# A change to a kernel

A Trainium2 kernel in raw Bass. Each change is traced through the code before it is run; then its result is given, and at the end why.

## The inputs

From the reference program:

~~~python
D_MODEL = 1024
BATCH = 1
SEQ = 256
DEPTH = 2
HEAD_DIM = 64
ROPE_THETA = 10000.0
A_Q_HEADS = 8
A_KV_HEADS = 2
A_WINDOW = 128
A_BLOCK = 128
B_Q_HEADS = 8
B_Q_RANK = 256
B_IDX_HEADS = 8
B_IDX_DIM = HEAD_DIM
B_TOPK_MAX = 256
B_QBLOCK = 128
C_HEADS = 16
C_BLOCK = 256
C_TOPK = 3
C_QCHUNK = 16
D_FF = 4 * D_MODEL
N_EVEN = (DEPTH + 1) // 2
N_ODD = DEPTH // 2
DN_ALPHA = (2 * DEPTH) ** 0.25
DN_BETA = (8 * DEPTH) ** -0.25
LN_EPS = 1e-5
RMS_EPS = 1e-6
AB_WIDTHS = (A_Q_HEADS * HEAD_DIM, A_KV_HEADS * HEAD_DIM, A_KV_HEADS * HEAD_DIM,
             B_Q_RANK, HEAD_DIM, HEAD_DIM, B_IDX_DIM, B_IDX_HEADS)
AB_IN_WIDTH = sum(AB_WIDTHS)
AB_MIX_WIDTH = (A_Q_HEADS + B_Q_HEADS) * HEAD_DIM
C_WIDTH = C_HEADS * HEAD_DIM
GRID_W = 64
NUM_MIXERS = 2
MIX_WIDTH = D_MODEL
A_HEADS = MIX_WIDTH // HEAD_DIM
A_WIN_ROWS = 8
A_WIN_COLS = 16
B_Q_HEADS_2 = MIX_WIDTH // HEAD_DIM
B_KV_HEADS = 4
B_QBLK = 128
ROPE_SECTION = HEAD_DIM // 2
PLE_DIM = 256
NORM_EPS = 1e-6
def setup_inputs(seed=0):
    out = dict(first_inputs(seed))
    for name, value in second_inputs(seed + 1).items():
        if name != "x":
            out[name + "_2"] = value
    return out
def setup_inputs(seed=0):
    import zlib
    import numpy as np
    out = dict(_drawn_inputs(seed))
    spreads = {}
    factors = {'ab_q_norm': 8.0,
     'ab_sinks': 8.0,
     'norm_g_2': 3.835,
     'a_rpb_2': 6.535,
     'b_q_norm_2': 8.0,
     'b_k_norm_2': 8.0,
     'ple_norm_g_2': 4.694}
    for name, (base, spread) in spreads.items():
        noise = np.random.default_rng([zlib.crc32(name.encode()), seed]).standard_normal(out[name].shape)
        drawn = base * np.exp(spread * noise) if base else spread * noise
        out[name] = __import__('jax').numpy.asarray(drawn.astype(out[name].dtype))
    for name, factor in factors.items():
        out[name] = (out[name] * factor).astype(out[name].dtype)
    return out
~~~

## The kernel

This version passes the check below. Parts that the changes do not touch are left out, as marked.

~~~python
from contextlib import ExitStack
import numpy as np
import concourse.bass as bass
from concourse import mybir
F32 = mybir.dt.float32
F32R = mybir.dt.float32r
BF16 = mybir.dt.bfloat16
I32 = mybir.dt.int32
U32 = mybir.dt.uint32
ALU = mybir.AluOpType
ACT = mybir.ActivationFunctionType
AX = mybir.AxisListType.X
P = 128
S = 256
T = S // P
D = 1024
KD = D // P
HD = 64
# ... lines 19 to 28 left out
TWO_PI = 2 * np.pi
C1 = 6.28125
C2 = float(np.float32(np.round((TWO_PI - C1) * 2 ** 20) / 2 ** 20))
C3 = float(np.float32(TWO_PI - C1 - C2))
ROUND = 1.5 * 2 ** 23
RSQRT_MAGIC = float(0x5F3759DF)
TILE = 2048
ADA_ORDER = ((0, 0), (0, 1), (0, 2), (1, 0), (1, 1), (1, 2), (2, 0), (2, 1), (3, 0), (3, 1), (2, 2), (3, 2))
LATE = {(3, 0), (3, 1)}
# ... lines 38 to 43 stand in the diff
_at = 0
for _name, _n in (("ident", P), ("ones", 1), ("sel", 2), ("axcos", T * HD), ("axsin", T * HD), ("near", GRID),
                  ("causal", P), ("window", P), ("invf", HD), ("sign", HD)):
# ... lines 47 to 49 left out
N_KEPT = CONST["causal"][0]
# ... lines 51 to 80 left out
def make_plan(R):
    plan, tiles = [], []
    count = {"split": 0, "ada": 0, "sums": 0, "product": 0, "job": 0, "rows": 0, "cut": 0, "pair": 0, "index": 0, "gated": 0, "ssq": 0, "high": 0, "x": 0, "half": 0}
# ... lines 84 to 89 left out
    def tick(name, n=1):
        count[name] += n
        return count[name]
    def rows():
        return tick("rows")
    def add(kind, **k):
        plan.append({"kind": kind, **k})
        return plan[-1]
    def banks(pairs=None):
        if pairs is None:
            b = 2 * (pair[0] % 2)
            pair[0] += 1
            pairs = (b, b + 1)
# ... lines 103 to 109 left out
    def job(kind, pairs=None, **k):
        return add(kind, banks=banks(pairs), job=tick("job"), **k)
    def linear(w, c0, width, kc, lhs, end, between=None):
        return linears([(w, c0, width, kc, lhs, end)], between)[0]
    def opened(w, c0, width, kc, lhs, end, pairs=None):
        held = []
        step = min(4, kc)
        v = w.rearrange("(k p) n -> p k n", p=P)
        def emit(h, ahead=None):
            if h == 0:
                held.extend(banks(pairs))
            n = tile(v[:, h * step:(h + 1) * step, c0:c0 + width], step, width, "split")
            last = h == kc // step - 1
            it = add("tokens", tile=n, kc=step, width=width, lhs=lhs, off=h * step, banks=held, first=h == 0, last=last,
                     cut=cuts[lhs][h], enter=h == 0, half=tick("half"), ahead_by=ahead)
            if last:
                it["end"] = end
            return it
        return emit
# ... lines 129 to 139 left out
                n = tile(v[:, h * step:(h + 1) * step, c0:c0 + width], step, width, "split")
# ... lines 141 to 151 left out
    def split_rows(src, chunks, dst, wait, affine=None, halves=(0, 1), turned=None, after=None, pairs=None):
        for half in halves:
            a = 4 * half
            n = min(4, chunks - a)
            nb = (n + 1) // 2
            if turned:
                it = turned[half]
                plan.append(it)
                it["kind"] = "turn_split"
            else:
                it = job("turn_split", pairs if chunks <= 4 else (4 + 2 * half, 5 + 2 * half), src=src, a=a, n=n, dst=dst,
                         wait=wait, affine=affine)
            if src == "x" and updated:
                it["updated"] = updated[half]
            it["banks"] = it["banks"][:nb]
            if nb == 1:
                uses[it["banks"][0][0] + 1] -= 1
            it["after"] = after or []
            it["high"] = tick("high")
            place = it["banks"][0][0] % 4
            it["emptied"] = cut_of.get(place, 0)
            tick("cut", nb)
            cut_of[place] = count["cut"]
            cuts[dst] = (count["cut"] if a == 0 else cuts[dst][0], count["cut"])
    def gate_row(s, pairs=None):
        how, value = ada_end[s, 2]
        it = job("gate_row", pairs, s=s, how=how, after=value)
        summed[2] = it["job"]
        return it
    def turn(cols, slots, after, wait=0, shared=0, bank=7, engine="act"):
        return add("turn", cols=cols, slots=slots, after=after, wait=wait, shared=shared, engine=engine, banks=banks((bank,)), job=tick("job"))
    def turn_all(cols, slot, after, wait, places):
        got = []
        for i, b in enumerate(places):
            got.append(turn(cols[2 * i:2 * i + 2], (slot + 2 * i, slot + 2 * i + 1), after, wait, bank=b))
# ... lines 187 to 189 left out
    def attention(spec):
# ... lines 191 to 193 left out
        def scores(p, turned, pairs=(2, 3)):
            mode, two = spec[2 * p][0], [i[1:] for i in spec[2 * p:2 * p + 2]]
# ... lines 196 to 198 left out
        def values(p, after=()):
# ... lines 200 to 205 left out
    def ada_tiles(n, bank=None):
        first = count["ada"]
        tick("ada", n)
        for i in range(first, first + n):
            (s, part), k = ADA_ORDER[i // 4], i % 4
            w = R["ada_w"][s // 2, s % 2].rearrange("(k p) n -> p k n", p=P)
            view = w[:, 2 * k:2 * k + 2, part * D:(part + 1) * D]
            if (s, part) in BY_MATMUL:
                tile(view, 2, D, "product")
                if k == 0:
                    ada_bank[s, part] = banks((bank,))[0]
                it = add("ada_product", n=tiles[-1]["n"], s=s, part=part, k=2 * k, banks=[ada_bank[s, part]])
                if k == 3:
                    end = add("ada_rows", s=s, part=part, banks=[ada_bank[s, part]], products=it["n"] + 1, after=summed.get(part))
                    ada_end[s, part] = ("rows", evicted(end))
            else:
                tile(view, 2, D, "sums")
                it = add("ada_sum", n=tiles[-1]["n"], s=s, part=part, k=2 * k, after=summed.get(part) if k == 0 and (s, part) not in LATE else None)
                if k == 3:
                    ada_end[s, part] = ("sums", 2 * (it["n"] + 1))
    def columns(s, part, pairs=None):
# ... lines 227 to 230 left out
        it = add("columns", s=s, part=part, how=how, after=value, banks=bk[:1], job=tick("job"))
# ... lines 232 to 246 left out
                    n = tile(w1[:, :, c0:c0 + 256], KD, 256, "split")
# ... lines 248 to 260 left out
                    t = tile(w2[:, k0:k0 + 4, n * 512:(n + 1) * 512], 4, 512, "split")
# ... lines 262 to 281 left out
    def norm_ln(s):
        it = add("ln", s=s)
        it["rows"] = tick("rows", 2)
        return it["rows"]
    def turned_rows(wait, s):
        split_rows("xhat", KD, "ht", wait, ("affine", s))
        next(i for i in plan if i["kind"] == "ln" and i["s"] == s - 1)["cut"] = count["cut"]
    def norm_rms(i):
        add("rms", ssq=count["ssq"], i=i)
    def x_rows(gain, half):
# ... lines 292 to 305 stand in the diff
    low = opened(w, 512, 512, KD, "ht", ("tok", 512, 1.0, 512), (0, 1))
    aq = opened(w, 0, 512, KD, "ht", ("tok", 0, -SCALE, 512), (2, 3))
    keys = opened(w, 1024, 200, KD, "ht", ("tok", 1024, 1.0, 200), (0, 1))
    low(0)
    ada_tiles(1, 7)
    low = low(1)
    ada_tiles(1)
    tick("ssq", T)
    add("low_rank", rows=rows(), after=evicted(low), ssq=count["ssq"])
    cq_rows = count["rows"]
    add("rope", what=[(512, 2, 2304, HD)], rows=rows(), after=evicted(low))
    ak_rows = count["rows"]
    aq(0)
    ada_tiles(1)
# ... lines 320 to 332 left out
    scores, probs, values = attention([("window", h // 2, h % 2, 4 + h // 4, 640 + HD * (h // 4), h) for h in range(8)]
                                      + [("sparse", 8 + h // 2, h % 2, 6, 1088, 8 + h) for h in range(8)])
# ... lines 335 to 392 left out
    scores, probs, values = attention([("causal", h // 2, h % 2, 8 + h // 2, 2048 + HD * h, h) for h in range(16)])
# ... lines 394 to 397 left out
    def turn_pair(p, items, wait):
        turned[p] = turn([P * p, D + P * p], (p, 8 + p), evicted(*items), wait)
# ... lines 400 to 451 left out
    def stream_rows():
        add("resid", s=3)
        tick("ssq", 4)
    def out_rows(i, steps, col):
        w = R[("a" if i == 0 else "b") + "_w_out_2"][0]
        y = [opened(w, n * 512, 512, KD, "ht", ("y_rms", n), (2 * n, 2 * n + 1)) for n in range(2)]
        def split(half):
            split_rows("o", KD, "ht", 0, halves=(half,), after=("gated", gated(half, col)["n"]))
        steps(y, split)
        for n in range(2):
            it = y[n](1)
            updated[n] = ("bank", evicted(it))
# ... lines 464 to 480 stand in the diff
    w = R["a_w_in_2"][0]
    q, k, v = ([opened(w, c0 + j * 512, 512, KD, "ht", ("tok", c0 + j * 512, (0, 0), 512), None if j == 0 and c0 < 2 * D else (0, 1))
                for j in range(2)] for c0 in (0, D, 2 * D))
    g = [opened(w, 3 * D + j * 512, 512, KD, "ht", ("silu", 3 * D + j * 512, (0, 1), 512, j), (0, 1)) for j in range(2)]
    scores, probs, values = attention([("near", h // 2, h % 2, 8 + h // 2, 2048 + HD * h, h) for h in range(16)])
# ... lines 486 to 493 left out
    bias_rows = count["rows"]
# ... lines 495 to 544 left out
    scores, probs, values = attention([("full", h // 2, h % 2, 8 + h // 4, 1280 + HD * (h // 4), h) for h in range(16)])
# ... lines 546 to 568 left out
    def after_full(y, split):
        split(0)
# ... lines 571 to 576 left out
        split(1)
    out_rows(1, after_full, 1536)
    add("final", ssq=count["ssq"], rows=tick("rows", 2))
    ordered = [i for i in plan if i["kind"] not in ("ada_sum", "ada_product", "ada_rows", "affine", "columns")]
    for it, after in zip(ordered, ordered[1:]):
        if "tile" in it:
            late = after["kind"] in ("turn_split", "ln", "index")
# ... lines 584 to 591 stand in the diff
            order.append(split[t["n"] + 2])
    for i, t in enumerate(tiles):
        t["turn"] = i
    held, filled = [None] * RAW_SLOTS, [0] * RAW_SLOTS
    for t in order:
        slot = min(range(RAW_SLOTS), key=lambda i: (held[i]["turn"] if held[i] else -1, i))
        filled[slot] += 1
# ... lines 599 to 605 stand in the diff
        def sb(name, shape, dt=F32):
            return ctx.enter_context(nc.sbuf_tensor(name, shape, dt))
        def sem(name):
            return ctx.enter_context(nc.semaphore(name))
        x = sb("x", [P, T, D])
        u = sb("u", [P, T, D])
        ht_hi = sb("ht_hi", [P, KD, S], F32R)
        ht_lo = sb("ht_lo", [P, KD, S], F32R)
        plt_hi = sb("plt_hi", [P, 2, S], F32R)
        plt_lo = sb("plt_lo", [P, 2, S], F32R)
        tok = sb("tok", [P, T, 4 * D])
        qkt = sb("qkt", [P, 16, S])
# ... lines 618 to 621 left out
        probs = sb("probs", [P, 2, 2, T, S])
        probs_t = sb("probs_t", [P, 2, 4, P])
        biased = sb("biased", [P, 2, T, S])
        tmp_a = sb("tmp_a", [P, 512])
# ... lines 626 to 631 left out
        pos_i = sb("pos_i", [P, T], I32)
        pos_f = sb("pos_f", [P, T])
        cosr = sb("cosr", [P, T, HD])
        sinr = sb("sinr", [P, T, HD])
# ... lines 636 to 650 left out
        maskb = sb("maskb", [P, 3, P], BF16)
        smask = sb("smask", [P, T, S], BF16)
        def over(owner, offset, name, shape, dt=F32):
            return nc.alloc_sbuf_tensor_at(name, shape, dt, offset=nc.lookup_mloc(owner).addr + offset)
        w_lo = over(raw, 0, "w_lo", [P, RAW_SLOTS, TILE], F32R)
        hid_hi = over(tok, 0, "hid_hi", [P, 2, KD, S], F32R)
        hid_lo = over(tok, 2 * KD * S * 4, "hid_lo", [P, 2, KD, S], F32R)
        g_row = over(near_bias, 0, "g_row", [P, D])
        b_row = over(near_bias, 4 * D, "b_row", [P, D])
        ada_sum = over(near_bias, 12 * D, "ada_sum", [P, 3, D])
        late_sum = over(qkt, 0, "late_sum", [P, 2, D])
        gate_row = over(near_bias, 8 * D, "gate_row", [P, D])
        score = over(plt_hi, 0, "score", [P, T, S])
        near_rev = over(qkt, 0, "near_rev", [P, 48, GRID])
        rpb_rows = over(qkt, 12 * D, "rpb_rows", [16, 7, 128])
        rpb_in_rows = over(probs_t, 0, "rpb_in_rows", [16, 7, 31])
        vec_rows = over(qkt, 4 * D, "vec_rows", [P, 2, P])
        early_consts = over(qkt, 8 * D, "early_consts", [P, N_CONST - N_KEPT])
        ax = over(near_bias, 8 * D, "ax", [P, 2, 2, T, HD])
# ... lines 670 to 676 stand in the diff
        bank = [ctx.enter_context(nc.psum_tensor(f"bank{b}", [P, 512], F32)) for b in range(8)]
        raw_in = [sem(f"raw_in{i}") for i in range(RAW_SLOTS)]
        const_in = sem("const_in")
# ... lines 680 to 683 left out
        p_in = [sem(f"p_in{i}") for i in range(2)]
        misc_in = sem("misc_in")
        rpb_in = sem("rpb_in")
# ... lines 687 to 692 stand in the diff
        tile_done = sem("tile_done")
        half_done = sem("half_done")
        sums_done = sem("sums_done")
        product_done = sem("product_done")
        job_done = sem("job_done")
        bank_free = [sem(f"bank_free{b}") for b in range(8)]
# ... lines 699 to 711 left out
        angle_ready = sem("angle_ready")
        sin_ready = sem("sin_ready")
# ... lines 714 to 718 left out
        head_out = sem("head_out")
# ... lines 720 to 726 left out
        def const(name):
            a, b = CONST[name]
            return consts[:, a:b] if b <= N_KEPT else early_consts[:, a - N_KEPT:b - N_KEPT]
        ident = const("ident")
# ... lines 731 to 733 left out
        def split_parts(n):
            t = split[n]
            size = t["kc"] * t["cols"]
            return w_hi[:, n % HIGH_SLOTS, 0:size], w_lo[:, t["slot"], 0:size]
        def views(n):
            return [v.rearrange("p (k n) -> p k n", k=split[n]["kc"]) for v in split_parts(n)]
        def source(it, t, c):
# ... lines 741 to 750 stand in the diff
            else:
                engine.wait_ge(tile_done, it["tile"] + 1)
        def rope_products(ops, q, ta, tb, nh, cos, sin, groups, half):
# ... lines 754 to 771 left out
        def turned_view(mode, p2):
            n = P * len(turned_blocks(mode))
# ... lines 774 to 776 left out
        def _(sp):
            sp.dma_start(consts[:, :], R["consts"][:, 0:N_KEPT]).then_inc(const_in, 16)
            ada_rows = R["ada_b"].rearrange("l s (j p) -> (l s j) p", p=P)
            ln_rows = [R[n].rearrange("l s (j p) -> (l s j) p", p=P) for n in ("ln_g", "ln_b")]
            sp.dma_start(vec_rows[0:96, 0, :], ada_rows).then_inc(vec_in, 16)
            sp.dma_start(vec_rows[96:104, 0, :], R["c"].rearrange("b (j p) -> (b j) p", p=P)).then_inc(vec_in, 16)
            sp.dma_start(vec_rows[0:32, 1, :], ln_rows[0]).then_inc(vec_in, 16)
            sp.dma_start(vec_rows[32:64, 1, :], ln_rows[1]).then_inc(vec_in, 16)
            for name, a, n in (("norm_g_2", 64, 16), ("ple_norm_g_2", 80, 16), ("ab_q_norm", 96, 2)):
# ... lines 786 to 794 stand in the diff
                    if old["kind"] == "split":
                        sp.wait_ge(tile_done, old["n"] + 1)
                    elif old["kind"] == "sums":
                        sp.wait_ge(sums_done, 2 * (old["n"] + 1))
                    else:
                        sp.wait_ge(product_done, old["n"] + 1)
                dst = raw_tile(t).rearrange("p (k n) -> p k n", k=t["kc"])
                sp.dma_start(dst, t["view"]).then_inc(raw_in[t["slot"]], 16)
            for t in range(T):
                sp.wait_ge(rows_ready, plan[-1]["rows"] - T + t + 1)
                sp.dma_start(out[0, t * P:(t + 1) * P, :], u[:, t, :]).then_inc(out_done, 16)
            sp.wait_ge(out_done, 16 * T)
        @block.gpsimd
        def _(pool):
            norms = [i for i in plan if i["kind"] == "ln"]
            tables = [i["rows"] for i in plan if i["kind"] == "bias_table"]
            def bias_rows():
                nc.gpsimd.memset(rpb_rows[:, :, :], 0.0).then_inc(pool_step, 1)
                pool.dma_start(rpb_in_rows[:, :, :], R["a_rpb_2"][0, :, 4:11, :]).then_inc(rpb_in, 16)
# ... lines 814 to 818 left out
                for half in range(2):
                    pool.dma_start(toeplitz[half, :, :, :], rpb_rows[:, 1 - half:7 - half, :]).then_inc(pad_out, 16)
                pool.wait_ge(pad_out, 32)
                for i, part in enumerate((1, 0)):
                    if i:
                        pool.wait_ge(rows_ready, tables[0])
                    for half in range(2):
                        pool.dma_start(
                            near_rev[half * GRID:(half + 1) * GRID, :, :],
                            bass.AP(toeplitz, ((half * 2 + part) * 48) * 128 + 1, [[1, GRID], [128, 48], [1, GRID]]),
                        ).then_inc(bias_in[part], 16)
# ... lines 830 to 835 stand in the diff
                pool.dma_start(g_row[:, :], R["ln_g"][s // 2, s % 2].partition_broadcast(P)).then_inc(row_in, 16)
                pool.dma_start(b_row[:, :], R["ln_b"][s // 2, s % 2].partition_broadcast(P)).then_inc(row_in, 16)
                pool.dma_start(gate_row[:, :], R["ada_b"][s // 2, s % 2, 2 * D:3 * D].partition_broadcast(P)).then_inc(gate_in, 16)
# ... lines 839 to 841 left out
                for t in range(0 if s < 3 else 1, T):
# ... lines 843 to 846 left out
                    pool_steps[0] += 1
                    pool.wait_ge(pool_step, pool_steps[0])
# ... lines 849 to 855 stand in the diff
                            pool.wait_ge(scaled, it["shared"])
                            q = tok[:, 1, it["what"][0][0]:it["what"][0][0] + 512]
# ... lines 858 to 863 left out
                    pool.dma_start(g_final[:, :], R["final_norm_g_2"].partition_broadcast(P)).then_inc(final_in, 16)
        @block.scalar
        def _(act):
            steps = [0]
            def link(ins):
                steps[0] += 1
                ins.then_inc(act_step, 1)
                act.wait_ge(act_step, steps[0])
            highs = [0]
            def split_high(until):
                for n in range(highs[0], min(until + 1, len(split))):
                    high_part(n)
                highs[0] = max(highs[0], until + 1)
            def high_part(n):
                t = split[n]
# ... lines 879 to 881 left out
                nc.scalar.activation(split_parts(n)[0], raw_tile(t), ACT.Copy).then_inc(high_done, 1)
# ... lines 883 to 885 left out
                squared[0] += 1
                act.wait_ge(ssq_ready, squared[0])
# ... lines 888 to 902 stand in the diff
                    for t in range(T):
                        nc.scalar.activation(junk[:, 0:256], tok[:, t, 768:1024], ACT.Square, accum_out=ssq[:, t, 0:1]).then_inc(ssq_ready, 1)
# ... lines 905 to 930 left out
                elif kind == "ada_rows":
# ... lines 932 to 935 left out
                    nc.scalar.activation(ada_sum[:, it["part"], 0:512], bank[b][:, :], ACT.Copy).then_inc(bank_free[b], 1)
# ... lines 937 to 942 left out
                elif kind in ("tokens", "hidden"):
                    n = it["tile"]
                    split_high(it["ahead"])
                    end = it.get("end")
                    if end is None:
                        continue
                    if end == "hidden":
# ... lines 950 to 956 left out
                        nc.scalar.activation(hid_hi[:, it["buf"], it["c0"]:it["c0"] + 2, :],
                                             full[:, b, :].rearrange("p (c s) -> p c s", c=2), ACT.Copy).then_inc(high_copied, 1)
                    elif end[0] in ("tok", "silu"):
                        c0, scale, width = end[1:4]
                        if isinstance(scale, tuple):
                            act.wait_ge(rms_ready, scale[0] + 1)
                        for t, (b, used) in enumerate(it["banks"]):
                            came(act, it, t)
                            value = rms[:, scale[0], scale[1], t:t + 1] if isinstance(scale, tuple) else scale
                            ins = nc.scalar.activation(tok[:, t, c0:c0 + width], bank[b][:, 0:width], ACT.Copy, scale=value)
# ... lines 967 to 972 stand in the diff
                            squares(t, end[1])
                    elif end[0] == "ple":
                        act.wait_ge(rms_ready, end[2] + 1)
                        for t, (b, used) in enumerate(it["banks"]):
                            came(act, it, t)
                            nc.scalar.activation(full[:, 2 * end[1] + t, :], bank[b][:, :], ACT.Tanh, scale=rms[:, end[2], 1, t:t + 1])\
                                .then_inc(bank_free[b], 1)
                        for t in range(T):
                            act.wait_ge(x_ready, it["x"] - T + t + 1)
                            squares(t, end[1])
# ... lines 983 to 997 left out
                elif kind == "scores":
                    mode, g = it["mode"], it["g"]
                    for j in range(2):
# ... lines 1001 to 1011 left out
                        for t in range(T):
                            m = head_cols(mode, t)
                            src = biased[:, j, t, :] if mode == "near" else bank[b][:, t * S:t * S + m]
                            ins = nc.scalar.activation(probs[:, g % 2, j, t, 0:m], src, ACT.Exp, bias=nmx[:, r, t, j:j + 1], scale=-1.0,
                                                       accum_out=sums[:, r, t, j:j + 1])
                        ins.then_inc(probs_ready if mode == "near" else bank_free[b], 1)
                elif kind == "probs":
                    g = it["g"]
                    for j in range(2):
# ... lines 1021 to 1025 left out
                        nc.scalar.activation(dst, bank[b][:, 0:n], ACT.Copy).then_inc(bank_free[b], 1)
        @block.tensor
        def _(pe):
# ... lines 1029 to 1032 left out
            for it in plan:
                kind = it["kind"]
                if kind == "turn_vectors":
# ... lines 1036 to 1039 left out
                    nc.tensor.transpose(bank[b][:, N_VEC_A:N_VEC_A + N_VEC_B], vec_rows[0:N_VEC_B, 1, :],
                                        ident[0:N_VEC_B, 0:N_VEC_B]).then_inc(job_done, 1)
# ... lines 1042 to 1087 left out
                elif kind == "turn_early" or kind == "turn_split" and not it.get("turned"):
# ... lines 1089 to 1091 left out
                    if it["wait"] and it["src"] != "xhat":
# ... lines 1093 to 1103 left out
                    if it["src"][0] == "p":
                        pe.wait_ge(p_in[it["src"][1]], 16)
# ... lines 1106 to 1166 left out
                elif kind in ("scores", "index"):
                    mode = it.get("mode", "index")
# ... lines 1169 to 1188 left out
                    for mm in done:
                        mm.then_inc(index_scores if mode == "index" else scores_ready, 1)
                elif kind == "probs":
                    mode, g = it["mode"], it["g"]
# ... lines 1193 to 1203 left out
                elif kind == "values":
                    mode = it["mode"]
# ... lines 1206 to 1222 left out
        def _(dve):
            steps = [0]
            def link(ins):
                steps[0] += 1
                ins.then_inc(dve_step, 1)
                dve.wait_ge(dve_step, steps[0])
            def affine(at):
                shift, scale = mod[:, at, 0:KD], mod[:, at, KD:2 * KD]
# ... lines 1231 to 1241 left out
            def split_low(until):
                for n in range(lows[0], min(until + 1, len(split))):
                    weight_low(n)
                lows[0] = max(lows[0], until + 1)
            def weight_low(n):
                hi, lo = split_parts(n)
                dve.wait_ge(high_done, n + 1)
                nc.vector.tensor_tensor(lo, raw_tile(split[n]), hi.bitcast(F32), ALU.subtract).then_inc(low_done, 1)
# ... lines 1250 to 1284 left out
            turned = next(i for i in plan if i["kind"] == "turn_vectors")
# ... lines 1286 to 1290 left out
            cvec = vec[:, VEC_A["c"]:VEC_A["c"] + KD]
            link(nc.vector.tensor_scalar(cs[:, 2, :], cvec, 0.5, None, ALU.mult))
# ... lines 1293 to 1318 stand in the diff
                    n, part, k0 = it["n"], it["part"], it["k"]
                    if it["after"]:
# ... lines 1321 to 1333 left out
                elif kind == "columns":
# ... lines 1335 to 1338 left out
                    dst, src = mod[:, it["s"], at:at + KD], bank[b][:, 0:KD]
                    if it["how"] == "rows":
                        dst, bias = (v.rearrange("p (c i) -> p i c", c=2) for v in (dst, bias))
                        src = src.rearrange("p (i c) -> p i c", c=2)
                    nc.vector.tensor_tensor(dst, src, bias, ALU.add).then_inc(bank_free[b], 1)
                    dve.wait_ge(bank_free[b], used + 1)
# ... lines 1345 to 1353 stand in the diff
                        link(nc.vector.tensor_tensor(sinr[:, t, :], sinr[:, t, :], const("sign"), ALU.mult))
                    dve.wait_ge(misc_in, 48)
                    link(nc.vector.tensor_scalar(sinks[:, 1, :], sinks[:, 0, :], -1.0, None, ALU.mult))
                elif kind == "gate_row":
                    dve.wait_ge(job_done, it["job"])
                    for n, (b, used) in enumerate(it["banks"]):
# ... lines 1360 to 1405 left out
                elif kind in ("tokens", "hidden"):
                    n = it["tile"]
                    split_low(it["ahead"])
                    end = it.get("end")
# ... lines 1410 to 1426 left out
                    elif end[0] == "y_ln":
                        if end[2]:
                            dve.wait_ge(resid_done, T * end[2])
                        cols = slice(end[1] * 512, (end[1] + 1) * 512)
                        for t, (b, used) in enumerate(it["banks"]):
                            came(dve, it, t)
                            nc.vector.tensor_tensor(tmp_a[:, :], bank[b][:, :], gate_row[:, cols], ALU.mult).then_inc(bank_free[b], 1)
                            dve.wait_ge(bank_free[b], used + 1)
                            link(nc.vector.scalar_tensor_tensor(u[:, t, cols], x[:, t, cols], ALPHA, tmp_a[:, :], ALU.mult, ALU.add))
                            link(nc.vector.bn_stats(stats[:, t, end[1], :], u[:, t, cols]))
                    elif end[0] == "silu":
                        for t, (b, used) in enumerate(it["banks"]):
                            dve.wait_ge(bank_free[b], used + 1)
                            g = tok[:, t, end[1]:end[1] + 512]
                            link(nc.vector.scalar_tensor_tensor(g, full[:, 2 * end[4] + t, :], 1.0, g, ALU.add, ALU.mult))
                    elif end[0] == "y_rms":
                        cols = slice(end[1] * 512, (end[1] + 1) * 512)
                        for t, (b, used) in enumerate(it["banks"]):
                            came(dve, it, t)
                            nc.vector.tensor_tensor(x[:, t, cols], bank[b][:, :], x[:, t, cols], ALU.add).then_inc(bank_free[b], 1)
# ... lines 1447 to 1452 stand in the diff
                            nc.vector.tensor_tensor(x[:, t, cols], x[:, t, cols], tmp_a[:, :], ALU.add).then_inc(x_ready, 1)
                            dve.wait_ge(x_ready, it["x"] - T + t + 1)
                elif kind == "ln":
                    for t in range(T):
                        link(nc.vector.bn_aggr(meanvar[:, t, :], stats[:, t, :, :]))
                    link(nc.vector.tensor_scalar(small[:, 0, 0:T], meanvar[:, :, 1], LN_EPS, None, ALU.add))
                    rsqrt(small[:, 0, 0:T], T)
                    for t in range(T):
# ... lines 1461 to 1539 left out
                elif kind == "index":
                    if it["p"] == 0:
                        link(nc.vector.tensor_scalar(iw[:, :, :], tok[:, :, 1216:1224], IW_SCALE, None, ALU.mult))
                    for j in range(2):
# ... lines 1544 to 1546 left out
                        for t in range(T):
                            m = head_cols("index", t)
                            src, w = biased[:, j, t, 0:m], iw[:, t, i:i + 1]
# ... lines 1550 to 1574 left out
                elif kind == "scores":
                    mode, g = it["mode"], it["g"]
                    r = g % PAIRS_HELD
                    for j in range(2):
# ... lines 1579 to 1594 left out
                        else:
                            for t in range(T):
                                ins = nc.vector.tensor_reduce(nmx[:, r, t, j:j + 1], bank[b][:, t * S:t * S + head_cols(mode, t)], AX, ALU.min)
                        if mode != "window":
                            ins.then_inc(negmax_ready, 1)
                    if mode == "window":
# ... lines 1601 to 1605 left out
                elif kind == "values":
                    mode, g = it["mode"], it["g"]
                    r = g % PAIRS_HELD
                    b, used = it["banks"][0]
                    hh = it["heads"][0][4]
                    if it["p"] == 0 and mode in ("causal", "near"):
                        dve.wait_ge(resid_done, {"causal": 2 * T, "near": 3 * T + 1}[mode])
                    if mode == "window":
                        link(nc.vector.tensor_tensor(sums[:, r, :, :], sums[:, r, :, :], sink_exp[:, r, :, :], ALU.add))
                    link(nc.vector.reciprocal(rs[:, :, :], sums[:, r, :, :]))
                    dve.wait_ge(head_out, 2 * g + 2)
                    o = u[:, :, hh * HD:(hh + 2) * HD].rearrange("p t (h d) -> p t h d", h=2)
                    nc.vector.tensor_tensor(o, bank[b][:, 0:T * P].rearrange("p (t h d) -> p t h d", t=T, h=2),
                                            rs[:, :, :].unsqueeze(3).broadcast_to([P, T, 2, HD]), ALU.mult).then_inc(bank_free[b], 1)
                    dve.wait_ge(bank_free[b], used + 1)
                elif kind == "gated":
                    for t in range(T):
                        o = u[:, t, it["half"] * 512:(it["half"] + 1) * 512]
                        nc.vector.tensor_tensor(o, o, tok[:, t, it["col"]:it["col"] + 512], ALU.mult).then_inc(gate_done, 1)
_INS = ["x", "c", "positions", "ab_w_in", "ab_q_norm", "ab_w_uq", "ab_w_uiq", "ab_sinks", "ab_w_out", "c_w_in", "c_w_out",
        "ada_w", "ada_b", "ln_g", "ln_b", "mlp_w1", "mlp_w2", "p_2", "norm_g_2", "a_w_in_2", "a_rpb_2", "a_w_out_2",
        "b_w_in_2", "b_q_norm_2", "b_k_norm_2", "b_w_out_2", "ple_norm_g_2", "ple_w_gate_2", "ple_w_proj_2", "final_norm_g_2"]
def kernel(**inputs):
# ... lines 1629 to 1631 left out
    arrays, rows = {}, {}
    for name in _INS:
        a = np.ascontiguousarray(inputs[name])
        arrays[f"in_{name}"] = a
        rows[name] = nc.dram_tensor(f"in_{name}", a.shape, mybir.dt.from_np(a.dtype), kind="ExternalInput").ap()
    arrays["in_consts"] = constants()
# ... lines 1638 to 1643 stand in the diff
~~~

## The check

Each version is built for the chip and then run in the instruction-level simulator with its race detector on. The run must end, and the outputs must be finite and agree with the reference within bounds. A version can fail by a data race, a semaphore race, a deadlock, NaN or inf, wrong values, a read of memory that it has not written, or a refusal by the build. The simulator fills memory that was never written with NaN and refuses most reads of bytes that still belong to an earlier tile.

## Change 1, to the kernel above

~~~diff
--- before.py
+++ after.py
@@ -38,6 +38,7 @@
 BY_MATMUL = {(0, 0), (0, 1), (0, 2), (1, 0), (1, 1), (1, 2), (2, 2), (3, 2)}
 RAW_SLOTS = 5
 PAIRS_HELD = 3
+KEPT = 2816
 BANDED = 4
 HIGH_SLOTS = 3
 CONST = {}
@@ -292,14 +293,20 @@
         split_rows("x", KD, "ht", 0, ("vec", gain), halves=(half,))
     job("turn_vectors")
     uses[1] -= 1
-    ada_tiles(4, 2)
+    kept = {}
+    for i in range(2):
+        split_rows(("p", i), 2, "plt", 0, halves=(0,), pairs=(4 + 2 * i, 5 + 2 * i))
+        for n in range(2):
+            kept[i, n] = opened(R["ple_w_proj_2"][i], n * 512, 512, 2, "plt", ("kept", i, n), (4 * (1 - n), 4 * (1 - n) + 1))(0, 1)
+            ada_tiles(1, 2)
+    add("angles")
     columns(0, 0, (0,))
     ada_tiles(4, 3)
     columns(0, 1, (1,))
     early = [job("turn_early", (4 + 2 * half, 5 + 2 * half), src="x", a=4 * half, n=4, dst="ht", wait=0,
                  affine=("affine", 0)) for half in range(2)]
     early = [{**it, "turned": True} for it in early]
-    add("first_split")
+    add("first_split", until=count["split"] + 1)
     w = R["ab_w_in"][0]
     split_rows("x", KD, "ht", 0, ("affine", 0), turned=early)
     add("rope_tables")
@@ -464,17 +471,14 @@
             if n == 0:
                 if i == 0:
                     add("axial_tables")
-                split_rows(("p", i), 2, "plt", 0, halves=(0,))
             tick("ssq", 2)
         x_rows(VEC_B["ple_g"] + KD * i, 0)
-        for n in range(2):
-            linear(R["ple_w_proj_2"][i], n * 512, 512, 2, "plt", ("tok", n * 512, 0.5, 512))
         x_rows(VEC_B["ple_g"] + KD * i, 1)
         norm_rms(2 * i + 1)
         for n in range(2):
             between = (lambda: x_rows(VEC_B["norm_g"] + KD, 0)) if n and i == 0 else None
             it = linear(R["ple_w_gate_2"][i], n * 512, 512, KD, "ht", ("ple", n, 2 * i + 1), between=between)
-            it["x"] = tick("x", 2)
+            it["x"], it["layer"] = tick("x", 2), i
             updated[n] = ("x", it["x"])
             tick("ssq", 2)
     split_rows("xhat", KD, "ht", last_rows, ("affine", 4))
@@ -584,8 +588,8 @@
             it["ahead"] = it["tile"] + (1 if late else 2) if it.get("ahead_by") is None else it["tile"] + it["ahead_by"]
     assert count["ada"] == 12 * N_SUB
     split = [t for t in tiles if t["kind"] == "split"]
-    order = tiles[:8] + split[:2]
-    for t in tiles[8:]:
+    order = tiles[:12] + split[4:6]
+    for t in tiles[12:]:
         if t["kind"] != "split":
             order.append(t)
         elif t["n"] + 2 < len(split):
@@ -599,7 +603,7 @@
         t["slot"], t["full"], t["old"] = slot, 16 * filled[slot], held[slot]
         held[slot] = t
     return plan, order, split, [t for t in tiles if t["kind"] == "sums"], [t for t in tiles if t["kind"] == "product"]
-def block_kernel(nc, R, out, toeplitz):
+def block_kernel(nc, R, out, toeplitz, projected_rows):
     plan, order, split, sum_tiles, product_tiles = make_plan(R)
     p_after = [2 * (max(i["g"] for i in plan if i["kind"] == "probs" and i["mode"] == mode) + 1) for mode in ("near", "full")]
     with ExitStack() as ctx:
@@ -670,7 +674,7 @@
         angle = over(biased, 0, "angle", [P, 3, T, HD])
         junk = over(probs, 4 * D, "junk", [P, 512])
         g_final = over(near_bias, 0, "g_final", [P, D])
-        p_rows = over(probs, 0, "p_rows", [P, T, S])
+        p_rows = over(probs, 0, "p_rows", [P, 2, T, S])
         pool_a = over(biased, 0, "pool_a", [P, 512])
         pool_b = over(biased, 2 * D, "pool_b", [P, 512])
         assert nc.lookup_mloc(near_bias).dims[1] >= 24 * D
@@ -687,6 +691,8 @@
         pad_out = sem("pad_out")
         bias_in = [sem(f"bias_in{i}") for i in range(2)]
         final_in = sem("final_in")
+        kept_out = [sem(f"kept_out{i}") for i in range(2)]
+        kept_in = [sem(f"kept_in{i}") for i in range(2)]
         out_done = sem("out_done")
         high_done = sem("high_done")
         low_done = sem("low_done")
@@ -741,10 +747,12 @@
             if it["src"] == "cq":
                 return tok[:, t, 768 + c * P:768 + (c + 1) * P]
             if it["src"][0] == "p":
-                return p_rows[:, t, c * P:(c + 1) * P]
+                return p_rows[:, it["src"][1], t, c * P:(c + 1) * P]
             return sources[it["src"]][:, t, c * P:(c + 1) * P]
         def sums_of(it):
             return (late_sum if (it["s"], it["part"]) in LATE else ada_sum)[:, it["part"], :]
+        def kept_rows(i, n, t):
+            return u[:, t, n * 512:(n + 1) * 512] if i == 0 else tok[:, t, KEPT + n * 512:KEPT + (n + 1) * 512]
         def came(engine, it, t):
             if t == 0:
                 engine.wait_ge(half_done, it["half"])
@@ -786,9 +794,11 @@
                 sp.dma_start(vec_rows[a:a + n, 1, :], R[name].rearrange("l (j p) -> (l j) p", p=P)).then_inc(vec_in, 16)
             with nc.allow_non_contiguous_dma("256 positions"):
                 sp.dma_start(pos_i[:, :], R["positions"][0].rearrange("(t p) -> p t", p=P)).then_inc(const_in, 16)
+            for i in range(2):
+                sp.dma_start(p_rows[:, i, :, :], R["p_2"][i, 0].rearrange("(t p) d -> p t d", p=P)).then_inc(p_in[i], 16)
             sp.dma_start(early_consts[:, :], R["consts"][:, N_KEPT:N_CONST]).then_inc(const_in, 16)
             for r, t in enumerate(order):
-                if r == 8:
+                if r == 12:
                     sp.dma_start(x[:, :, :], R["x"][0].rearrange("(t p) d -> p t d", p=P)).then_inc(x_in, 16)
                 old = t["old"]
                 if old:
@@ -830,6 +840,13 @@
             pool.dma_start(sinks[:, 0, :], R["ab_sinks"][0].partition_broadcast(P)).then_inc(misc_in, 16)
             pool.dma_start(gain[:, 0, :], R["b_q_norm_2"][0].partition_broadcast(P)).then_inc(misc_in, 16)
             pool.dma_start(gain[:, 1, :], R["b_k_norm_2"][0].partition_broadcast(P)).then_inc(misc_in, 16)
+            for i in range(2):
+                for it in plan:
+                    if it.get("end") and it["end"][0:2] == ("kept", i):
+                        for b, used in it["banks"]:
+                            pool.wait_ge(bank_free[b], used + 1)
+                src = u[:, :, :] if i == 0 else tok[:, :, KEPT:KEPT + D]
+                pool.dma_start(projected_rows[i].rearrange("(t p) d -> p t d", p=P), src).then_inc(kept_out[i], 16)
             for s in range(N_SUB):
                 if s:
                     pool.wait_ge(resid_done, T * s)
@@ -849,7 +866,8 @@
                     nc.gpsimd.tensor_tensor(x[:, t, :], x[:, t, :], b_row[:, :], ALU.add).then_inc(resid_done, 1)
             for i in range(2):
                 pool.wait_ge(probs_turned, p_after[i])
-                pool.dma_start(p_rows[:, :, :], R["p_2"][i, 0].rearrange("(t p) d -> p t d", p=P)).then_inc(p_in[i], 16)
+                pool.wait_ge(kept_out[i], 16)
+                pool.dma_start(tok[:, :, 0:D], projected_rows[i].rearrange("(t p) d -> p t d", p=P)).then_inc(kept_in[i], 16)
                 if i == 0:
                     for it in plan:
                         if it["kind"] == "qk_rope" and it["shared"]:
@@ -888,15 +906,16 @@
             squared = [0]
             act.wait_ge(bank_free[0], 1)
             nc.scalar.activation(cs[:, 1, :], vec[:, VEC_A["c"]:VEC_A["c"] + KD], ACT.Tanh, scale=0.5).then_inc(tanh_ready, 1)
-            act.wait_ge(angle_ready, 1)
-            nc.scalar.activation(sinr[:, :, :], angle[:, 1, :, :], ACT.Sin).then_inc(sin_ready, 1)
-            nc.scalar.activation(cosr[:, :, :], angle[:, 2, :, :], ACT.Sin).then_inc(sin_ready, 1)
             for it in plan:
                 kind = it["kind"]
                 if kind == "first_split":
-                    split_high(1)
+                    split_high(it["until"])
                 elif kind == "prepare":
                     split_high(it["until"])
+                elif kind == "angles":
+                    act.wait_ge(angle_ready, 1)
+                    nc.scalar.activation(sinr[:, :, :], angle[:, 1, :, :], ACT.Sin).then_inc(sin_ready, 1)
+                    nc.scalar.activation(cosr[:, :, :], angle[:, 2, :, :], ACT.Sin).then_inc(sin_ready, 1)
                 elif kind == "low_rank":
                     for b, used in it["after"]:
                         act.wait_ge(bank_free[b], used)
@@ -967,6 +986,10 @@
                             if end[0] == "silu":
                                 ins = nc.scalar.activation(full[:, 2 * end[4] + t, :], bank[b][:, :], ACT.Tanh, scale=value)
                             ins.then_inc(bank_free[b], 1)
+                    elif end[0] == "kept":
+                        for t, (b, used) in enumerate(it["banks"]):
+                            came(act, it, t)
+                            nc.scalar.activation(kept_rows(end[1], end[2], t), bank[b][:, :], ACT.Copy, scale=0.5).then_inc(bank_free[b], 1)
                     elif end[0] == "y_rms":
                         for t, (b, used) in enumerate(it["banks"]):
                             act.wait_ge(bank_free[b], used + 1)
@@ -1293,26 +1316,6 @@
             dve.wait_ge(tanh_ready, 1)
             nc.vector.scalar_tensor_tensor(cs[:, 0, :], cs[:, 1, :], 1.0, cs[:, 2, :], ALU.add, ALU.mult).then_inc(silu_ready, 1)
             dve.wait_ge(silu_ready, 1)
-            for m, name in enumerate(("ident", "window", "causal")):
-                link(nc.vector.tensor_copy(maskb[:, m, :], const(name)))
-            link(nc.vector.tensor_copy(pos_f[:, :], pos_i[:, :]))
-            for t in range(T):
-                link(nc.vector.tensor_scalar(angle[:, 0, t, :], const("invf"), pos_f[:, t:t + 1], None, ALU.mult))
-            for j, turn in ((1, 0.0), (2, 0.25)):
-                k = tmp_a[:, 0:T * HD]
-                a0 = angle[:, 0, :, :].rearrange("p t d -> p (t d)")
-                r = angle[:, j, :, :].rearrange("p t d -> p (t d)")
-                link(nc.vector.tensor_scalar(k, a0, float(1 / TWO_PI), turn, ALU.mult, ALU.add))
-                link(nc.vector.tensor_scalar(k, k, ROUND, -ROUND, ALU.add, ALU.add))
-                link(nc.vector.scalar_tensor_tensor(r, k, -C1, a0, ALU.mult, ALU.add))
-                link(nc.vector.scalar_tensor_tensor(r, k, -C2, r, ALU.mult, ALU.add))
-                link(nc.vector.scalar_tensor_tensor(r, k, -C3, r, ALU.mult, ALU.add))
-                link(nc.vector.tensor_scalar(r, r, float(turn * TWO_PI), 3.1415925, ALU.add, ALU.min))
-                ins = nc.vector.tensor_scalar(r, r, -3.1415925, None, ALU.max)
-                if j == 2:
-                    ins.then_inc(angle_ready, 1)
-                else:
-                    link(ins)
             for it in plan:
                 kind = it["kind"]
                 if kind == "ada_sum":
@@ -1345,9 +1348,30 @@
                 elif kind == "affine":
                     affine(it["s"])
                 elif kind == "first_split":
-                    split_low(0)
+                    split_low(it["until"] - 1)
                 elif kind == "prepare":
                     split_low(it["until"])
+                elif kind == "angles":
+                    for m, name in enumerate(("ident", "window", "causal")):
+                        link(nc.vector.tensor_copy(maskb[:, m, :], const(name)))
+                    link(nc.vector.tensor_copy(pos_f[:, :], pos_i[:, :]))
+                    for t in range(T):
+                        link(nc.vector.tensor_scalar(angle[:, 0, t, :], const("invf"), pos_f[:, t:t + 1], None, ALU.mult))
+                    for j, turn in ((1, 0.0), (2, 0.25)):
+                        k = tmp_a[:, 0:T * HD]
+                        a0 = angle[:, 0, :, :].rearrange("p t d -> p (t d)")
+                        r = angle[:, j, :, :].rearrange("p t d -> p (t d)")
+                        link(nc.vector.tensor_scalar(k, a0, float(1 / TWO_PI), turn, ALU.mult, ALU.add))
+                        link(nc.vector.tensor_scalar(k, k, ROUND, -ROUND, ALU.add, ALU.add))
+                        link(nc.vector.scalar_tensor_tensor(r, k, -C1, a0, ALU.mult, ALU.add))
+                        link(nc.vector.scalar_tensor_tensor(r, k, -C2, r, ALU.mult, ALU.add))
+                        link(nc.vector.scalar_tensor_tensor(r, k, -C3, r, ALU.mult, ALU.add))
+                        link(nc.vector.tensor_scalar(r, r, float(turn * TWO_PI), 3.1415925, ALU.add, ALU.min))
+                        ins = nc.vector.tensor_scalar(r, r, -3.1415925, None, ALU.max)
+                        if j == 2:
+                            ins.then_inc(angle_ready, 1)
+                        else:
+                            link(ins)
                 elif kind == "rope_tables":
                     dve.wait_ge(sin_ready, 2)
                     for t in range(T):
@@ -1447,6 +1471,7 @@
                             dve.wait_ge(bank_free[b], used + 1)
                     elif end[0] == "ple":
                         cols = slice(end[1] * 512, (end[1] + 1) * 512)
+                        dve.wait_ge(kept_in[it["layer"]], 16)
                         for t, (b, used) in enumerate(it["banks"]):
                             dve.wait_ge(bank_free[b], used + 1)
                             link(nc.vector.scalar_tensor_tensor(tmp_a[:, :], full[:, 2 * end[1] + t, :], 1.0, tok[:, t, cols], ALU.add, ALU.mult))
@@ -1638,6 +1663,7 @@
     rows["consts"] = nc.dram_tensor("in_consts", (P, N_CONST), F32, kind="ExternalInput").ap()
     out = nc.dram_tensor("out_0", (1, S, D), F32, kind="ExternalOutput").ap()
     toeplitz = nc.dram_tensor("toeplitz", (2, 16, 6, 128), F32, kind="Internal")
-    block_kernel(nc, rows, out, toeplitz)
+    projected_rows = nc.dram_tensor("projected_rows", (2, S, D), F32, kind="Internal").ap()
+    block_kernel(nc, rows, out, toeplitz, projected_rows)
     r = run_bass_kernel_spmd(nc, [arrays], core_ids=[0])
     return r.results[0]["out_0"]
~~~

### Trace

1. Hunks in order.
 - `KEPT = 2816` is added, a column offset in `tok`.
 - At plan start, two `split_rows(("p", i), ...)` use banks 4 and 6. Four "kept" token tiles use banks (4,5) and (0,1). Four ada tiles go on bank 2, then an "angles" item. `first_split` gains `until`.
 - The ple section loses its p split and its projection linears; `it["layer"]` is added.
 - `order` takes `tiles[:12] + split[4:6]`.
 - `block_kernel` gains the DRAM tensor `projected_rows`.
 - `p_rows` becomes `[P, 2, T, S]` over `probs`; semaphores `kept_out` and `kept_in` are added; `source` and `kept_rows` follow.
 - SP loads p early, and x at r == 12.
 - Pool stores the kept rows to DRAM, and later loads them into `tok[:, :, 0:D]`.
 - ACT and DVE move the angle work into "angles". ACT evicts "kept". DVE "ple" waits on `kept_in`.

2. `p_rows` size: 2·2·256·4 = 4096 bytes from offset 0 of `probs` (8192 bytes). `junk` starts at 4·D = 4096, so the two meet without overlap. `tok` columns 2816 to 3839 lie inside 4096, and a slice of 1024 matches D.

3. Could the tile order deadlock? The order is s0,a0,s1,a1,s2,a2,s3,a3,a4..a7,s4,s5 over five slots.
 - Index 5 (a2) waits for s0, index 6 (s3) for a0, index 7 (a3) for s1.
 - Index 8 (a4) waits for a1, 9 for s2, 10 for a2, 11 (a7) for s3, 12 (s4) for a3, 13 (s5) for a4.
 - At kept tile 3, ACT runs `split_high(4)` before its eviction, so it waits for s4, hence for s3 and a3 on PE.
 - Tile 3 was split at tile 2 (`ahead` = 3), so PE can run s3. Its banks 0 and 1 were evicted at tile 1. The product a3 follows on bank 2 and needs no eviction of tile 3. No cycle appears.

4. High slots: part 4 takes slot 1, last used by tile 1, and part 5 takes slot 2, last used by tile 2; both are done by then. `first_split` has `until` = 4+1 = 5, so high reaches 5 and low reaches 4, the old pattern shifted by four. For later split tiles, n ≥ 4 appends n+2 ≥ 6, so no split tile is skipped or repeated.

5. Banks of the p splits: `chunks` = 2 gives n = 2, nb = 1, so bank 4 or 6 is used and the unused neighbour's count is taken back by `uses[it["banks"][0][0] + 1] -= 1`. For kc = 2, `step` is 2 and the single half is both first and last.

6. `plt` is rewritten for i = 1 while the i = 0 matmuls may still read it? The second transposes come after those matmuls on PE, and matmuls start and complete in program order. The evictors consume the later transposes, so the reads are over.

7. Angles: `tmp_a`, `angle`, `pos_f` and `early_consts` are used by the same engine as before, only later. ACT waits for `angle_ready`, and DVE `rope_tables` still waits for `sin_ready` 2. The moved block carries its waits with it. The earlier `const_in` wait is in left-out lines.

8. The late load: Pool waits for `probs_turned` at `p_after[i]` and for `kept_out[i]`, then writes `tok[:, :, 0:D]`. By then the q columns 0 to 1023 have been turned, because every probability of that mixer follows its q transposes. DVE reads them after `dve.wait_ge(kept_in[it["layer"]], 16)`. Both the DRAM round trip and the SBUF read are ordered by completion counts.

9. The early store, write to read: ACT writes `u` (i = 0) and `tok[:, t, 2816:3840]` (i = 1) with increments of `bank_free`. Pool waits `bank_free[b], used + 1` for both banks of every kept item. Read after write is closed.

10. The early store, read to next write: who waits until the store has finished reading `u`? The store increments `kept_out[0]`. Its only printed wait is `pool.wait_ge(kept_out[i], 16)`, which stands after the whole `for s in range(N_SUB)` loop.
 - DVE "values" writes `o = u[:, :, hh * HD:(hh + 2) * HD]`. It waits for `resid_done` only when the mode is in `("causal", "near")`. The first attention is "window", so its first write, columns 0 to 127, waits for `head_out` 2 and earlier DVE work only.
 - `head_out` comes through the PE and ACT chain: scores, exp, transposes. None of these waits for `kept_out`.
 - `dve.wait_ge(misc_in, 48)` covers three DMAs issued before the store, so it does not cover the store.

11. Could a later Pool DMA order it? The s = 0 rows (`row_in`, `gate_in`) are issued behind the store on the same queue. The Trainium skill's DMA page says that two DMAs through one engine are not ordered for a kernel author, and that the completion semaphore is the ordering available. Its note on strongly ordered semaphore writes gives some physical cover once `gate_in` is full, but where the first gate row stands relative to the window values is in left-out lines. No printed DVE wait precedes the write for that reason.

12. The same question for `tok[:, :, 2816:3840]`: `hid_hi` and `hid_lo` cover 32 KiB of `tok` and are written in the MLP after the first norm. Pool's `resid_done` of s = 0 comes after the store was issued, not after a wait on `kept_out[1]`. So that reuse also lacks a direct completion edge, though much time lies between.

13. Other operands: a Copy with scale 0.5 from PSUM to SBUF on ACT is legal. The store is SBUF to DRAM without a cast. A string end such as "hidden" sliced `[0:2]` simply compares unequal to the tuple.

14. Weighing: tile order, banks and sizes close. What stays open is the Pool DMA's read of `u` against DVE's window-attention write, with `tok` under `hid_hi` second. In time the store is early and probably finished, so values would likely be right, but a detector that asks for an ordering edge finds none in the printed lines. The forecast is a data race on `u`. The remaining chance of a pass rests on queue order or a left-out wait that supplies the edge.

Verdict before the run: it fails with a data race (chance of passing: 37 in 100).

### Result

The version failed with a data race.

~~~text
RaceCondition: Single-core race (core 0)
WRITE(u) without proper synchronization with prior op READ(u) that updates kept_out0 to 16, but this WRITE only waited on kept_out0 >= 0. The prior op is SDMA packets on SWDGE queue 0 (qPoolDynamic) engines 0,1,2,3,4,5,6,7,8,9,10,11,12,13,14,15 (#3 on engine 0).
Prior Instruction I-467 :  PL DMACopy wait:S[bank_free1]>=1 out=[dt.float32@projected_rows_set:[[1024, 128], [131072, 2], [1, 1024]]] in=[dt.float32@u_set:[[2048, 128], [1024, 2], [1, 1024]]] queue=qPoolDynamic mode=Copy oob_is_err=True cce_op=AluOpType.bypass single_packet=False ant_dge_precooked=False  update:S[kept_out0]+=16
Current Instruction I-8568 : DVE TensorTensor wait:S[head_out]>=2 out=[dt.float32@u_set:[[2048, 128], [1024, 2], [1, 128]]] in=[dt.float32@bank6_set:[[512, 128], [1, 256]], dt.float32@rs_set:[[4, 128], [1, 4], [0, 64]]] op=AluOpType.mult  update:S[bank_free6]++1
~~~

## Trying a fix

Step 10 found this fault: I-467 is the early store reading `u` and raising `kept_out0` to 16; I-8568 is the first window "values" write, waiting only for `head_out` 2. DVE can be made to wait for `kept_out[0]`, and for `kept_out[1]` as a guard for step 12's reuse.

~~~diff
--- before.py
+++ after.py
@@ -1636,4 +1636,7 @@
                     if it["p"] == 0 and mode in ("causal", "near"):
                         dve.wait_ge(resid_done, {"causal": 2 * T, "near": 3 * T + 1}[mode])
+                    if it["p"] == 0 and mode == "window":
+                        for done in kept_out:
+                            dve.wait_ge(done, 16)
                     if mode == "window":
                         link(nc.vector.tensor_tensor(sums[:, r, :, :], sums[:, r, :, :], sink_exp[:, r, :, :], ALU.add))
~~~

DVE now holds its first write of `u` until both stores have finished. The first MLP's `hid_hi` and `hid_lo` writes follow DVE work behind that wait, directly or through PE. Pool issues both stores after early evictions only, so no cycle appears. Each count is exactly 16. The remaining risk is a hidden fault in the late load into `tok[:, :, 0:D]` or in left-out lines. Chance of passing: 80 in 100.

The patched version passed the check.

The run confirms that the two waits remove the reported race and that no other finding follows; the patched version was not run on a chip. The wait on `kept_out[0]` cures the fault. The wait on `kept_out[1]` was not tested alone, and it stands earlier than the first MLP's writes of `hid_hi` and `hid_lo` need. The link from it to the `hid_hi` writes rests partly on left-out lines.

## Why change 1 failed

The rule is in the Trainium skill's DMA page: data is known to have moved only when the full completion increment has arrived. That holds for the bytes a DMA reads as well: a compute engine's later write of them needs an order after the completion. Before the change the "window" write needed no such wait, because the only printed DMA that read `u` was SP's store to `out` at the end.

On a chip the store is issued many instructions earlier and probably ends in time, but no printed line guarantees it (not run). Lines left out might order it through `gate_in`, so harm is unclear.

The trace in hindsight. Step 10 decided it, and it holds. Step 11 left open whether `gate_in` orders the write, since lines are left out; the message settles that the checker found no such edge. The second place, named in step 12, was not reported; the patched version waits for `kept_out[1]` as well, at the first "window" values. Whether that wait is needed was not run. Steps 7, 8 and 11 rested partly on left-out lines.

To carry over. When a change adds a DMA that stores an SBUF buffer out early, look for the first later write of those bytes on each compute engine and check that it is ordered after the store's full completion count, not only that the store waited for its producers. By queue order alone, a later DMA that writes those bytes is ordered after the store's reads at most within one ring; across rings, wait for the completion count too.
